# A change to a kernel

A Trainium2 kernel in raw Bass. Each change is traced through the code before it is run; then its result is given, and at the end why.

## The inputs

From the reference program:

~~~python
D_MODEL = 1024
BATCH = 1
SEQ = 256
DEPTH = 2
GRID_W = 64
D_MIX = D_MODEL
GROUP_W = D_MIX // 4
HEAD_DIM = 64
CONV_A_WIDTH = 31
GQA_HEADS = GROUP_W // HEAD_DIM
GQA_KV_HEADS = 2
CHUNK = 128
SGU_GROUPS = GROUP_W // HEAD_DIM
SGU_GROUP_DIM = GROUP_W // SGU_GROUPS
MLA_HEADS = GROUP_W // HEAD_DIM
MLA_Q_LORA = 3 * D_MODEL // 16
MLA_KV_LORA = D_MODEL // 8
MLA_NOPE = 64
MLA_ROPE = 32
MLA_V = GROUP_W // MLA_HEADS
Q_BLOCK = 128
ROPE_THETA = 10000.0
D_FF = 2816
FFN_CONV_WIDTH = 3
DEEPNORM_ALPHA = (2 * DEPTH) ** 0.25
DEEPNORM_BETA = (8 * DEPTH) ** -0.25
LN_EPS = 1e-5
RMS_EPS = 1e-6
SPLIT_SIZES = (2 * GROUP_W,
               GQA_HEADS * HEAD_DIM,
               GQA_KV_HEADS * HEAD_DIM,
               GQA_KV_HEADS * HEAD_DIM,
               2 * GROUP_W,
               MLA_Q_LORA,
               MLA_KV_LORA,
               MLA_ROPE)
D_IN_PROJ = sum(SPLIT_SIZES)
FFN_RESIDUAL = 0.5
SSD_HEADS = 16
SSD_HEAD_DIM = 64
SSD_GROUPS = 2
BLOCK = 128
def setup_inputs(seed=0):
    out = dict(first_inputs(seed))
    for name, value in second_inputs(seed + 1).items():
        if name != "x":
            out[name + "_2"] = value
    return out
def setup_inputs(seed=0):
    import zlib
    import numpy as np
    out = dict(_drawn_inputs(seed))
    spreads = {}
    factors = {'conv_a_b': 6.826,
     'ln_a_g': 8.0,
     'ln_a_b': 8.0,
     'qk_norm_q': 8.0,
     'qk_norm_k': 8.0,
     'sgu_ln_g': 8.0,
     'sgu_ln_b': 8.0,
     'sgu_b': 8.0,
     'mla_q_norm': 8.0,
     'mla_kv_norm': 8.0,
     'ffn_conv_b': 5.047,
     'mem_norm_2': 7.318,
     'mem_knorm_2': 8.0,
     'ssd_conv_b_2': 3.876,
     'attn_bqkv_2': 4.558,
     'attn_qnorm_2': 7.924,
     'attn_knorm_2': 8.0,
     'attn_sinks_2': 117.503,
     'attn_bo_2': 4.145,
     'xattn_norm_2': 8.0,
     'xattn_qnorm_2': 8.0}
    for name, (base, spread) in spreads.items():
        noise = np.random.default_rng([zlib.crc32(name.encode()), seed]).standard_normal(out[name].shape)
        drawn = base * np.exp(spread * noise) if base else spread * noise
        out[name] = __import__('jax').numpy.asarray(drawn.astype(out[name].dtype))
    for name, factor in factors.items():
        out[name] = (out[name] * factor).astype(out[name].dtype)
    return out
~~~

## The kernel

This version passes the check below. Parts that the changes do not touch are left out, as marked.

~~~python
from contextlib import ExitStack
import numpy as np
import concourse.bass as bass
from concourse import mybir
ALU = mybir.AluOpType
ACT = mybir.ActivationFunctionType
F32 = mybir.dt.float32
F32R = mybir.dt.float32r
AX_X = mybir.AxisListType.X
P = 128
T = 256
TT = T // P
D = 1024
KT = D // P
HALF = 512
DFF = 2816
CHUNK_F = 256
NCHUNK = DFF // CHUNK_F
# ... lines 19 to 29 left out
TURNS = (NCHUNK - 1) // 2
# ... lines 31 to 42 left out
    at, out = 0, {}
# ... lines 44 to 51 left out
        at, w = cols[name]
# ... lines 53 to 95 left out
        at, w = cols[name]
# ... lines 97 to 109 left out
    for part in range(3):
# ... lines 111 to 127 left out
        at = 0
# ... lines 129 to 167 left out
class Count:
    def __init__(self):
        self.value, self.per, self.turn, self.start = {}, {}, None, {}
    def next(self, sem, k=1):
        key = id(sem)
        self.value[key] = self.value.get(key, 0) + k
        if self.turn is None:
            return self.value[key]
        assert key in self.per, "a semaphore that the loop doesn't declare"
        return self.turn * self.per[key] + self.value[key]
    def enter(self, turn, per):
        self.turn, self.per = turn, {id(s): k for s, k in per}
        self.start = {k: self.value.get(k, 0) for k in self.per}
    def leave(self, turns):
        for k, per in self.per.items():
            assert self.value.get(k, 0) - self.start[k] == per, "signals per turn"
            self.value[k] = self.start[k] + per * turns
        self.turn, self.per = None, {}
class Names:
    def __init__(self):
        self.fills = [0] * 8
        self.of = {}
# ... lines 190 to 192 left out
        self.of[name] = (bank, self.fills[bank])
        return self.fills[bank]
def attention_heads(kind, buf, l=0):
    heads = []
    if kind == "gqa":
        for h in range(4):
            r, kv = 64 * (h % 2), h // 2
            q, k, v = buf["q"], buf["k"], buf["v"]
            heads.append(dict(
# ... lines 202 to 205 left out
                scale=0.125, h=h))
    elif kind == "mla":
        for h in range(4):
            q, k, v = buf["q"], buf["k"], buf["v"]
            r = 64 * (h % 2)
            heads.append(dict(
# ... lines 212 to 215 left out
                scale=96.0 ** -0.5, h=h))
# ... lines 217 to 228 left out
def mixed_block_kernel(nc, inp, consts, mem_dram, out, upto=None):
# ... lines 230 to 234 left out
    with ExitStack() as ctx:
        def sb(name, shape, dt=F32):
            return ctx.enter_context(nc.sbuf_tensor(name, shape, dt))
        def sem(name):
            return ctx.enter_context(nc.semaphore(name))
        bank = [ctx.enter_context(nc.psum_tensor(f"bank{b}", [P, HALF], F32)) for b in range(8)]
# ... lines 241 to 254 left out
        par = sb("par", [P, ngroups, P])
# ... lines 256 to 278 left out
        def carve(phase, *dims, at=None):
            n = int(np.prod(dims))
            a = top.get(phase, 0) if at is None else at
            assert a + n <= WORK, (phase, a + n)
            if at is None:
                top[phase] = a + n
            v = work[:, a:a + n]
            if len(dims) == 2:
                return v.rearrange("p (a b) -> p a b", a=dims[0])
            if len(dims) == 3:
                return v.rearrange("p (a b c) -> p a b c", a=dims[0], b=dims[1])
            return v
        f_raw = carve("ffn", 2, HALF)
        f_silu = carve("ffn", 2, HALF)
        f_gate = carve("ffn", 2, 2, T)
# ... lines 294 to 299 stand in the diff
        top["mixer"] = top["ssd"] = top["swa"] = top["xat"] = top["att"]
        gate_a = carve("mixer", HALF, at=0)
        a_pad = carve("mixer", 2, T + 2 * PAD_A)
        a_acc = carve("mixer", 2, T)
        g_raw = carve("mixer", 3, T)
        a_sq = g_raw[:, 0:2, :]
        a_sd = g_raw[:, 2, :]
        g_prob = carve("mixer", 2, HALF, at=top["mixer"])
        g_sq = carve("mixer", 3, T)
        g_sd = carve("mixer", 3, T)
        g_q = carve("mixer", 2, T)
# ... lines 311 to 359 left out
        w_pt = carve("swa", 2, 3 * P, at=FFN_TOP + 1024)
# ... lines 361 to 380 left out
        m_turned = carve("values", KT, T, at=FFN_TOP)
# ... lines 382 to 391 left out
        def par_col(name, i=0):
            g, at, _ = prow[name]
            return par[:, g, at + i:at + i + 1]
# ... lines 395 to 403 left out
        bank_full = [sem(f"bank_full{b}") for b in range(8)]
        bank_drained = [sem(f"bank_drained{b}") for b in range(8)]
# ... lines 406 to 411 left out
        x_in = sem("x_in")
        memx_in = sem("memx_in")
        wide_in = sem("wide_in")
        wide_used = sem("wide_used")
        x_done = sem("x_done")
        small_in = sem("small_in")
        z_ready = sem("z_ready")
        sd_ready = sem("sd_ready")
        var_ready = sem("var_ready")
        center_ready = sem("center_ready")
# ... lines 422 to 427 stand in the diff
        anorm_ready = sem("anorm_ready")
        branch_a = sem("branch_a")
        sq_ready = sem("sq_ready")
        sq_added = sem("sq_added")
        query_squared = sem("query_squared")
        headsd_ready = sem("headsd_ready")
        norm_ready = sem("norm_ready")
        rot_ready = sem("rot_ready")
        rounded = sem("rounded")
        max_ready = sem("max_ready")
# ... lines 438 to 457 left out
        vec_step = sem("vec_step")
# ... lines 459 to 476 left out
        RESIDUAL |= {("ffn", l): (f"conv{l}", None) for l in range(2)}
        VALUES_SAVED = {key: 16 * (4 + n) for n, key in enumerate(VALUE_JOBS)}
# ... lines 479 to 517 left out
        SMALL_AT, at = {}, 0
# ... lines 519 to 550 left out
        def _(pe):
            seen = Count()
            mm = pe.matmul
            def claim(b, name):
                n = names.claim(b, name)
                if n >= 2:
                    pe.wait_ge(bank_drained[b], n - 1)
                return bank[b]
            def taken(name):
                b, n = names.of[name]
                pe.wait_ge(bank_drained[b], n)
# ... lines 562 to 571 left out
            class First:
                def __init__(self):
                    self.due = True
                def __call__(self, ins):
                    if self.due:
                        ins.then_inc(unit_passed, 1)
                    self.due = False
                    return ins
# ... lines 580 to 615 left out
            def pair_fm(unit, b, name):
                w = weights(unit, (KT, 256))
                dst = claim(b, name)
                both_tiles(dst, w, First()).then_inc(bank_full[b], 1)
# ... lines 620 to 655 left out
            def turn_parts(src, tag, before, value):
# ... lines 657 to 660 left out
                else:
                    pe.wait_ge(value_in, 32 * (list(VALUE_JOBS).index(value) + 1))
# ... lines 663 to 678 left out
            def finish_rows(tag, bank_done):
# ... lines 680 to 684 left out
                def part(tt, h):
# ... lines 686 to 746 left out
            def start():
# ... lines 748 to 767 left out
                token_major(claim(3, "memv5")[:, 0:256], w, 0, 0, 256, First()).then_inc(bank_full[3], 1)
# ... lines 769 to 779 left out
            def norm(tag, l):
                if tag in ("mix", "ffn", "mix_norm_2"):
                    turn_parts(z, f"{tag}{l}", RESIDUAL[tag, l][0], (tag, l) if (tag, l) in VALUE_JOBS else None)
            def ffn_any(tag, prev, scaled):
# ... lines 784 to 787 left out
                def split_unit(k, turns, a):
                    pe.wait_ge(unit_split, q0 + k + 1 if turns is None else turns * 6 + q0 + k + 1)
                    return [w[:, (q0 + k) % RING, :].rearrange("p (a b) -> p a b", a=a) for w in (w_hi, w_lo)]
                def up_pair(k, b, turns):
                    w = split_unit(k, turns, KT)
                    both_tiles(bank[b], w, First()).then_inc(bank_full[b], 1)
                claim(0, f"{tag}.g0")
                up_pair(0, 0, None)
                claim(2, f"{tag}.u0")
                up_pair(1, 2, None)
# ... lines 798 to 805 left out
                def down(k, c, turns, last=False):
                    pe.wait_ge(act_split, have + c + 1 if turns is None else turns * 2 + have + c + 1)
                    w = split_unit(k, turns, 2)
                    first = First()
# ... lines 810 to 823 left out
                def tile_halves(b, w, j, first):
                    for k in range(KT):
                        first(mm(bank[b][:, :], w[0][:, k, P * j:P * j + P],
                                 xt_both[:, k, :, :].rearrange("p v t -> p (v t)"), start=k == 0, stop=False))
                    for k in range(KT):
                        ins = mm(bank[b][:, 0:T], w[1][:, k, P * j:P * j + P], xt_hi[:, k, :], start=False,
                                 stop=k == KT - 1)
                    ins.then_inc(bank_full[b], 1)
                base = {b: names.fills[b] for b in range(4)}
                with pe.Fori(0, TURNS, 1) as i:
                    for c in (1, 2):
                        k = 2 + 3 * (c - 1)
                        if scaled:
                            for banks, kk in (((1, 3), k), ((0, 2), k + 1)):
                                w, first = split_unit(kk, i, KT), First()
                                for j, b in enumerate(banks):
# ... lines 840 to 848 stand in the diff
                        if scaled:
                            for j, b in enumerate(banks):
# ... lines 851 to 859 stand in the diff
                ffn_any(f"{kind}.{l}", "ffn1" if (kind, l) == ("ffn1", 0) else f"{kind}_norm_2{l}", True)
            def convffn(l):
                ffn_any(f"conv{l}", f"mix{l}", False)
            def attention(heads, tag, behind={}, query=None, between=lambda: None):
                def scores(h, d):
                    if query is not None:
                        taken(query(h))
                    b = (0, 1, 6, 7)[h]
                    claim(b, f"{tag}.s{h}")
                    for t in range(TT):
# ... lines 870 to 884 left out
                def values(h, d):
# ... lines 886 to 891 left out
                    for c, v in enumerate(d["v"]):
# ... lines 893 to 909 left out
            def mixer(l):
# ... lines 911 to 917 left out
                first = First()
# ... lines 919 to 1115 left out
            def ssd():
# ... lines 1117 to 1121 left out
                feature_major(bank[0][0:16, 0:T], w, 0, 16, First()).then_inc(bank_full[0], 1)
# ... lines 1123 to 1388 left out
        def _(act):
            seen = Count()
            def step(ins):
                ins.then_inc(act_step, 1)
                act.wait_ge(act_step, seen.next(act_step))
            def full(name):
                b, n = names.of[name]
                act.wait_ge(bank_full[b], n)
                return bank[b]
            def taken(name):
                b, n = names.of[name]
                act.wait_ge(bank_drained[b], n)
            def drained(name, ins):
                ins.then_inc(bank_drained[names.of[name][0]], 1)
            def copy(dst, src):
                return act.activation(dst, src, ACT.Copy)
            split_next = [0]
            def split():
                q = split_next[0]
                split_next[0] += 1
                slot, value, begun, n = split_waits(q)
                act.wait_ge(landed[slot], value)
                if begun is not None:
                    act.wait_ge(unit_passed, begun)
                copy(w_hi[:, q % RING, 0:n], raw[:, slot, 0:n]).then_inc(hi_ready, 1)
            def split_in_loop(tag, k, turn):
                q = place[f"{tag}.gate0"][3] + k
                slot, value, begun, n = split_waits(q)
                act.wait_ge(landed[slot], turn * 32 + value)
                act.wait_ge(unit_passed, turn * 6 + begun)
                copy(w_hi[:, q % RING, :], raw[:, slot, :]).then_inc(hi_ready, 1)
            def take_stream(tag, gain, bias=None):
                for k in range(KT):
# ... lines 1422 to 1425 left out
                    if bias is None:
                        act.activation(xt_hi[:, k, :], src, ACT.Identity, scale=gain(k),
                                       bias=0.0).then_inc(xhi_ready, 1)
# ... lines 1429 to 1439 left out
            def start():
# ... lines 1441 to 1444 left out
                for tt in range(TT):
                    step(act.activation(z[:, tt, :], memx[:, tt, :], ACT.Square, accum_out=st[:, tt:tt + 1]))
                    act.activation(st[:, 2 + tt:3 + tt], st[:, tt:tt + 1], ACT.Sqrt, scale=1.0 / D,
                                   bias=eps[:, 1:2]).then_inc(sd_ready, 1)
                def take_parameters(first, n):
                    b = full(f"par{first}")
                    drained(f"par{first}", copy(par[:, first:first + n, :], b[:, 0:P * n]))
# ... lines 1452 to 1456 left out
                def key(j):
                    b = full(f"memk{j}")
                    drained(f"memk{j}", copy(mem_k[:, 2 * j:2 * j + 2, :], b[:, :]))
# ... lines 1460 to 1468 left out
                for tt in range(TT):
                    act.wait_ge(var_ready, seen.next(var_ready))
                    act.activation(sd[:, tt:tt + 1], mv[:, tt, 1:2], ACT.Sqrt, bias=eps[:, 0:1]).then_inc(sd_ready, 1)
# ... lines 1472 to 1477 left out
                drained("memv4", copy(mem_v[:, :, 0:256], b[:, :]))
# ... lines 1479 to 1481 left out
                drained("memv5", copy(mem_v[:, 0, 256:512], b[:, 0:256]))
# ... lines 1483 to 1488 left out
            def deviation(tag, h):
                b = full(f"{tag}.ms{h}")
                drained(f"{tag}.ms{h}", act.activation(x_sd[:, h, :], b[:, 0:T], ACT.Sqrt, bias=eps[:, 1:2]))
            def value_copy(tag, l):
                if (tag, l) in VALUE_JOBS:
                    b = full(f"{tag}{l}.value")
                    act.wait_ge(mem_out, VALUES_SAVED[tag, l] - 16)
                    drained(f"{tag}{l}.value", copy(v_out, b[:, 0:256]))
            def norm(tag, l):
                if tag in ("mix", "ffn"):
                    for tt in range(TT):
                        act.wait_ge(var_ready, seen.next(var_ready))
                        act.activation(sd[:, tt:tt + 1], mv[:, tt, 1:2], ACT.Sqrt,
                                       bias=eps[:, 0:1]).then_inc(sd_ready, 1)
# ... lines 1503 to 1516 left out
                def deviations(t0, t1):
                    act.activation(sd[:, t0:t1], st[:, t0:t1], ACT.Sqrt, scale=1.0 / D,
                                   bias=eps[:, 1:2]).then_inc(sd_ready, 1)
# ... lines 1520 to 1534 left out
            def after_ffn(tag):
                split_next[0] += 6 * TURNS
                if split_next[0] < len(split_order):
                    split()
            def ffn(kind, l):
                tag = f"{kind}.{l}"
                def copy_halves(what, c, turn):
                    for j in range(2):
                        b, n = names.of[f"{tag}.{what}{c}.{j}"]
                        act.wait_ge(bank_full[b], turn * 2 + n)
                        copy(f_low[:, "gu".index(what), j, :], bank[b][:, T:2 * T]).then_inc(half_copied, 1)
                def silu(c):
                    act.activation(f_silu[:, c % 2, :], f_gate[:, c % 2, :, :], ACT.Silu).then_inc(silu_ready, 1)
# ... lines 1548 to 1551 left out
                drained(f"{tag}.rb", copy(rb[:, :], b[:, 0:T]))
                taken(f"{tag}.g0")
                silu(0)
                with act.Fori(0, TURNS, 1) as i:
                    seen.enter(i, [(gate_scaled, 2)])
                    for c in (1, 2):
                        split_in_loop(tag, 3 * c + 1, i)
                        copy_halves("g", c, i)
                        split_in_loop(tag, 3 * c + 2, i)
                        act.wait_ge(gate_scaled, seen.next(gate_scaled))
                        silu(c)
                        copy_halves("u", c, i)
                        split_in_loop(tag, 3 * c + 3, i)
                    seen.leave(TURNS)
                after_ffn(tag)
# ... lines 1567 to 1597 stand in the diff
                    d = heads[h]
                    if d["last"]:
                        g = sum(e["last"] for e in heads[:h])
                        b = full(f"{tag}.o{g}")
                        if len(d["v"]) == 2:
                            drained(f"{tag}.o{g}", copy(mix[:, d["tile"]:d["tile"] + 2, :], b[:, :]))
                        else:
                            drained(f"{tag}.o{g}", copy(mix[:, d["tile"], :], b[:, 0:T]))
                for h, d in enumerate(heads):
                    act.wait_ge(max_ready, seen.next(max_ready))
                    b = full(f"{tag}.s{h}")
                    for t in range(TT):
                        at, n = d["at"][t], d["keys"][t]
                        scale = qscale[:, h, t:t + 1] if d["scale"] is None else d["scale"]
                        ins = act.activation(prob[:, h % 2, at:at + n], b[:, at:at + n], ACT.Exp,
                                             scale=scale, bias=nmax[:, h % 2, t:t + 1],
# ... lines 1614 to 1625 left out
            def turned_probs(h, heads, tag):
                b = full(f"{tag}.p{h}")
                n = sum(heads[h]["keys"])
                drained(f"{tag}.p{h}", copy(prob_t[:, h % 2, 0:n], b[:, 0:n]))
            def mixer(l):
# ... lines 1631 to 1638 left out
                drained(f"{t}.q", act.activation(g_raw[:, 0:2, :], b[:, :], ACT.Copy, scale=par_col("qk_norm_q", l)))
# ... lines 1640 to 1642 left out
                copy(g_raw[:, 2, :], b[:, 0:T])
                drained(f"{t}.kv", copy(g_v[:, :, :], b[:, T:2 * T]))
# ... lines 1645 to 1647 left out
                act.activation(m_c[:, 0, :], b[:, 0:T], ACT.Copy, scale=par_col("mla_q_norm", 2 * l))
                act.activation(m_c[0:64, 1, :], b[0:64, T:2 * T], ACT.Copy, scale=par_col("mla_q_norm", 2 * l + 1)[0:64])
                k = full(f"{t}.kms")
                drained(f"{t}.kms", act.activation(g_sd[:, 2, :], k[:, 0:T], ACT.Sqrt, bias=eps[:, 1:2]))
                k = full(f"{t}.qss")
                drained(f"{t}.qss", act.activation(g_dev.rearrange("p a b -> p (a b)"), k[:, 0:8], ACT.Sqrt, scale=64.0,
                                                   bias=eps[:, 2:3]))
# ... lines 1655 to 1659 left out
                copy(m_c[:, 2, :], b[:, 0:T])
                drained(f"{t}.ckv", copy(m_kr[64:96, :], b[64:96, T:2 * T]))
                b = full(f"{t}.cms")
                act.activation(m_sd[:, 1, :], b[:, 0:T], ACT.Sqrt, scale=1.0 / 128, bias=eps[:, 1:2])
                drained(f"{t}.cms", act.activation(m_dev[:, :], b[:, T:T + TT], ACT.Sqrt, scale=0.5, bias=eps[:, 3:4]))
                def exponentials(p, parts=(0, 1)):
                    if 0 in parts:
                        act.wait_ge(max_ready, seen.next(max_ready))
                    for i in parts:
                        b = full(f"{t}.s{p}{i}")
                        for tt in range(TT):
                            scale = g_qs[:, 2 * p + i, tt:tt + 1] if p < 2 else m_qs[:, tt:tt + 1]
# ... lines 1672 to 1675 left out
                def turned_pair(p):
                    for i in range(2):
                        b = full(f"{t}.p{p}{i}")
                        drained(f"{t}.p{p}{i}", copy(prob_t[:, i, :], b[:, :]))
                def result(p):
# ... lines 1681 to 1684 left out
                    copy(act_hi[:, 0, p % 2, :], b[:, 0:T]).then_inc(rounded, 1)
# ... lines 1686 to 1688 left out
                def deviation_a():
                    b = full(f"{t}.avar")
                    drained(f"{t}.avar", act.activation(a_dev[:, :], b[:, 0:TT], ACT.Sqrt, bias=eps[:, 0:1]))
                def activate_a():
                    act.wait_ge(anorm_ready, seen.next(anorm_ready))
                    for j in range(2):
                        ins = act.activation(mix[:, j, :], a_acc[:, j, :], ACT.Silu,
                                             scale=par_col("ln_a_g", 2 * l + j), bias=par_col("ln_a_b", 2 * l + j))
# ... lines 1697 to 1704 left out
                drained(f"{t}.sw", copy(sgu_wt[:, :, :], b[:, :]))
                b = full(f"{t}.mr")
                copy(m_qr, b[:, 0:T]).then_inc(turned_ready, 1)
# ... lines 1708 to 1710 left out
                drained(f"{t}.mq", copy(m_qn[:, :, :], b[:, :]))
                result(0)
                b = full(f"{t}.mk")
                drained(f"{t}.mk", copy(m_kn[:, :, :], b[:, :]))
                b = full(f"{t}.mv")
                drained(f"{t}.mv", copy(m_v[:, :, :], b[:, :]))
                act.wait_ge(var_ready, seen.next(var_ready))
                act.activation(sd[:, 0:TT], mv[:, :, 1], ACT.Sqrt, bias=eps[:, 0:1]).then_inc(sd_ready, 1)
# ... lines 1719 to 1735 left out
            def ssd():
# ... lines 1737 to 1744 left out
                def turned_inputs(tt):
                    for h in range(2):
                        b = full(f"sxt{tt}{h}")
                        drained(f"sxt{tt}{h}", copy(s_xtok[:, tt, HALF * h:HALF * h + HALF], b[:, :]))
# ... lines 1749 to 1751 left out
                def gate_input(j):
                    b = full(f"sz{j}")
                    drained(f"sz{j}", copy(s_z[:, :, 256 * j:256 * j + 256], b[:, :]))
                def squares(g):
                    for tt in range(TT):
# ... lines 1757 to 1761 left out
                        act.activation(st[:, 16 + i:17 + i], st[:, 8 + i:9 + i], ACT.Sqrt,
                                       scale=1.0 / HALF, bias=eps[:, 1:2]).then_inc(sd_ready, 1)
                split()
                for j in range(6):
                    split()
                    b = full(f"sx{j}")
                    for e in range(2):
                        k = 2 * j + e
                        ins = act.activation(s_x[:, k, :], b[:, T * e:T * e + T], ACT.Identity,
                                             scale=par_col("ssd_conv_w_2", 36 + k), bias=par_col("ssd_conv_b_2", k))
# ... lines 1772 to 1775 left out
                drained("sdtt", copy(s_acst[0:16, :], b[0:16, 0:T]))
# ... lines 1777 to 1790 left out
                drained("sbt", copy(s_btok[:, :, :], b[:, 0:2 * P]))
# ... lines 1792 to 1796 left out
                for g in range(2):
                    b = full(f"sst{g}")
                    drained(f"sst{g}", copy(s_state[:, g, :], b[:, :]))
# ... lines 1800 to 1819 left out
                act.activation(s_z[:, :, :], s_z[:, :, :], ACT.Silu).then_inc(zgate_ready, 1)
                for k in range(4):
                    b = full(f"spo{k}")
                    for j in range(2):
                        ins = act.activation(mix[:, 8 + 2 * k + j, :], b[:, T * j:T * j + T], ACT.Copy,
                                             scale=par_col("pool_scale_2", 2 * k + j))
# ... lines 1826 to 1830 left out
                for b in (0, 2):
                    full(f"sy.t{b}")
                    for j in range(2):
                        k = 4 * (b // 2) + 2 * j
                        ins = act.activation(mix[:, k, :], bank[b][:, T * j:T * j + T], ACT.Identity,
                                             scale=par_col("ssd_norm_2", k))
                    drained(f"sy.t{b}", ins)
                out_rows(6)
            def activate_xbc(j):
                taken(f"sx{j}")
                act.activation(s_x[:, 2 * j:2 * j + 2, :], s_x[:, 2 * j:2 * j + 2, :], ACT.Silu).then_inc(xbc_ready, 1)
            def swa():
                def keys():
                    b = full("w4")
                    for i in range(2):
                        ins = act.activation(w_q[:, 8 + i, :], b[:, T * i:T * i + T], ACT.Identity,
                                             bias=par_col("attn_bqkv_2", 8 + i))
# ... lines 1848 to 1850 left out
                def key_deviation():
                    b = full("wms")
                    drained("wms", act.activation(w_sq[:, 0:2, :], b[:, :], ACT.Sqrt, bias=eps[:, 1:2]))
                def queries(j):
                    b = full(f"w{j}")
                    for i in range(2):
                        k = 2 * j + i
                        ins = act.activation(w_sq[:, 2 + 2 * (j % 2) + i, :], b[:, T * i:T * i + T], ACT.Square,
                                             bias=par_col("attn_bqkv_2", k))
                    ins.then_inc(sq_ready, 1)
                    for i in range(2):
                        k = 2 * j + i
                        ins = act.activation(w_q[:, k, :], b[:, T * i:T * i + T], ACT.Identity,
                                             scale=par_col("attn_qnorm_2"), bias=w_gained[:, k:k + 1])
                    drained(f"w{j}", ins)
                def deviations(j):
                    b = full(f"wss{j}")
                    part = w_sd[:, 2 * j:2 * j + (2 if j < 2 else 4), :, :].rearrange("p a b c -> p (a b c)")
                    drained(f"wss{j}", act.activation(part, b[:, 0:8 if j < 2 else 16], ACT.Sqrt, scale=64.0,
                                                      bias=eps[:, 2:3]))
                def exponentials(p):
                    act.wait_ge(max_ready, seen.next(max_ready))
                    for e in range(2):
                        for tt, n, at in ((0, P, 0), (1, T, P)):
                            part = w_prob[:, 2 * (p % 3) + e, at:at + n]
                            act.activation(part, part, ACT.Exp, scale=w_qs[:, p, e, tt:tt + 1],
                                           bias=w_nmax[:, p % 2, e, tt:tt + 1],
                                           accum_out=w_expsum[:, p % 2, e, tt:tt + 1])
                    for e in range(2):
                        ins = act.activation(w_sinkexp[:, p % 2, e, :], w_nmax[:, p % 2, e, :], ACT.Exp,
                                             bias=w_sink[:, 0, 2 * p + e:2 * p + e + 1])
# ... lines 1882 to 1934 left out
            def xattn(l):
                split()
                for j in range(4):
# ... lines 1938 to 1941 left out
                    for c in range(2):
                        ins = act.activation(x_q[:, 2 * j + c, :], b[:, T * c:T * c + T], ACT.Copy,
                                             scale=par_col("xattn_qnorm_2", 2 * l + c))
# ... lines 1945 to 1953 left out
        def _(dve):
            seen = Count()
            def step(ins):
                ins.then_inc(vec_step, 1)
                dve.wait_ge(vec_step, seen.next(vec_step))
            def full(name):
                b, n = names.of[name]
                dve.wait_ge(bank_full[b], n)
                return bank[b]
            def taken(name):
                b, n = names.of[name]
                dve.wait_ge(bank_drained[b], n)
            def drained(name, ins):
                ins.then_inc(bank_drained[names.of[name][0]], 1)
            def stt(out, in0, scalar, in1, op0, op1):
                return dve.scalar_tensor_tensor(out=out, in0=in0, scalar=scalar, in1=in1, op0=op0, op1=op1)
            def tt_(out, in0, in1, op):
                return dve.tensor_tensor(out=out, in0=in0, in1=in1, op=op)
# ... lines 1972 to 1979 left out
            def split():
                q = split_next[0]
                split_next[0] += 1
                slot, _, _, n = split_waits(q)
                dve.wait_ge(hi_ready, q + 1)
                tt_(w_lo[:, q % RING, 0:n], raw[:, slot, 0:n], w_hi[:, q % RING, 0:n].bitcast(F32),
                    ALU.subtract).then_inc(unit_split, 1)
            def split_half(i):
# ... lines 1988 to 1990 left out
                part = slice(n * i, n * i + n)
# ... lines 1992 to 1995 left out
            def split_in_loop(tag, k, turn):
                q = place[f"{tag}.gate0"][3] + k
                slot = split_waits(q)[0]
                dve.wait_ge(hi_ready, turn * 6 + q + 1)
                tt_(w_lo[:, q % RING, :], raw[:, slot, :], w_hi[:, q % RING, :].bitcast(F32),
                    ALU.subtract).then_inc(unit_split, 1)
# ... lines 2002 to 2018 left out
            def take_stream(tag, gain, biased=False):
                if biased:
                    for pair in range(4):
                        part, b = slice(2 * pair, 2 * pair + 2), 2 * (pair // 2)
# ... lines 2023 to 2045 left out
            def stats_half(tt, h, src):
                dve.bn_stats(bn[:, tt, h, :], src[:, HALF * h:HALF * h + HALF]).then_inc(vec_step, 1)
                seen.next(vec_step)
            def aggregate(tt):
                dve.wait_ge(vec_step, seen.next(vec_step, 0))
# ... lines 2051 to 2106 left out
            def residual(tag, l, tt, h):
                name, factor = RESIDUAL[tag, l]
                b = full(f"{name}.{tt}{h}")
                part = x[:, tt, HALF * h:HALF * h + HALF]
# ... lines 2111 to 2127 left out
            def layer_norm(tag, l):
# ... lines 2129 to 2155 left out
                if (tag, l) == ("ffn", 1):
                    dve.wait_ge(wide_in, 32 * 5)
                    dve.wait_ge(z_ready, seen.next(z_ready, 3))
                    for tt in range(TT):
                        step(tt_(x[:, tt, :], z[:, tt, :], wide[:, 0, :], ALU.mult))
                        tt_(x[:, tt, :], x[:, tt, :], wide[:, 1, :], ALU.add).then_inc(wide_used, 1)
# ... lines 2162 to 2174 left out
            def deferred_norm(tag, l):
# ... lines 2176 to 2185 left out
                if tag == "xattn_norm_2":
                    step(dve.tensor_scalar(vcol[:, :], st[:, 0:TT], RMS_EPS / D, RMS_EPS * RMS_EPS, ALU.mult, ALU.add))
# ... lines 2188 to 2191 left out
            def after_ffn(tag):
                split_next[0] += 6 * TURNS
                if split_next[0] < len(split_order):
                    split_late.append(True)
            def ffn(kind, l):
                tag = f"{kind}.{l}"
                def first_gate():
                    b = full(f"{tag}.g0")
                    drained(f"{tag}.g0", tt_(f_gate[:, 0, :, :], two(b[:, :]), spread(rb[:, :], 2), ALU.mult))
                def first_product():
                    dve.wait_ge(silu_ready, seen.next(silu_ready))
                    b = full(f"{tag}.u0")
                    drained(f"{tag}.u0", tt_(f_raw[:, 0, :], f_silu[:, 0, :], b[:, :], ALU.mult))
                    taken(f"{tag}.u0")
                    split_operand(0, two(f_raw[:, 0, :]))
                def add_halves(dst, what, c, turn):
                    for j in range(2):
                        b, n = names.of[f"{tag}.{what}{c}.{j}"]
                        dve.wait_ge(bank_full[b], turn * 2 + n)
                        dve.wait_ge(half_copied, seen.next(half_copied))
                        tt_(dst[:, c % 2, j, :], bank[b][:, 0:T], f_low[:, "gu".index(what), j, :],
                            ALU.add).then_inc(bank_drained[b], 1)
                def halves_added(what, c, turn):
                    for j in range(2):
                        b, n = names.of[f"{tag}.{what}{c}.{j}"]
                        dve.wait_ge(bank_drained[b], turn * 2 + n)
                def gate(c, turn):
                    add_halves(f_gate, "g", c, turn)
                    halves_added("g", c, turn)
                    tt_(f_gate[:, c % 2, :, :], f_gate[:, c % 2, :, :], spread(rb[:, :], 2),
                        ALU.mult).then_inc(gate_scaled, 1)
                def chunk(c, turn):
                    add_halves(f_up, "u", c, turn)
                    halves_added("u", c, turn)
                    dve.wait_ge(silu_ready, seen.next(silu_ready))
                    step(tt_(two(f_raw[:, c % 2, :]), two(f_silu[:, c % 2, :]), f_up[:, c % 2, :, :], ALU.mult))
                    split_operand(c % 2, two(f_raw[:, c % 2, :]))
# ... lines 2229 to 2234 left out
                with dve.Fori(0, TURNS, 1) as i:
                    seen.enter(i, [(vec_step, 4), (silu_ready, 2), (half_copied, 8)])
                    for c in (1, 2):
                        split_in_loop(tag, 3 * c + 1, i)
                        gate(c, i)
                        split_in_loop(tag, 3 * c + 2, i)
                        chunk(c, i)
                        split_in_loop(tag, 3 * c + 3, i)
                    seen.leave(TURNS)
                after_ffn(tag)
# ... lines 2245 to 2283 stand in the diff
                def maxima(h):
                    d = heads[h]
                    b = full(f"{tag}.s{h}")
                    step(dve.tensor_reduce(rmax[:, h % 2, :], two(b[:, :]), AX_X, ALU.max))
                    if d["scale"] is None:
                        stt(nmax[:, h % 2, :], rmax[:, h % 2, :], -1.0, qscale[:, h, :],
                            ALU.mult, ALU.mult).then_inc(max_ready, 1)
                        return
                    dve.tensor_scalar(nmax[:, h % 2, :], rmax[:, h % 2, :], -d["scale"], None,
                                      ALU.mult).then_inc(max_ready, 1)
                def finish(h):
# ... lines 2295 to 2297 left out
                    for t in range(TT):
                        part = prob[:, h % 2, d["at"][t]:d["at"][t] + d["keys"][t]]
                        ins = dve.tensor_scalar(part, part, rsum[:, h % 2, t:t + 1], None, ALU.mult)
# ... lines 2301 to 2308 left out
            def mixer(l):
# ... lines 2310 to 2312 left out
                def bias_rows(tt):
                    return tt_(x[:, tt, :], x[:, tt, :], wide[:, 1, :], ALU.add)
# ... lines 2315 to 2323 left out
                for j in range(2):
                    dve.tensor_scalar(a_acc[:, j, :], a_pad[:, j, 0:T], par[:, g, j:j + 1],
                                      par_col("conv_a_b", 2 * l + j), ALU.mult, ALU.add).then_inc(vec_step, 1)
                done = seen.next(vec_step, 2)
                def taps(tap0, turns, done):
                    with dve.Fori(0, turns, 1) as i:
                        for k in range(2):
                            for j in range(2):
                                dve.wait_ge(vec_step, i * 4 + done - 1 + 2 * k + j)
                                stt(a_acc[:, j, :], a_pad[:, j, bass.ds(i * 2 + tap0 + k, T)],
                                    par[:, g, bass.ds(i * 4 + 2 * (tap0 + k) + j, 1)], a_acc[:, j, :],
                                    ALU.mult, ALU.add).then_inc(vec_step, 1)
                    done = seen.next(vec_step, 4 * turns)
                    dve.wait_ge(vec_step, done)
                    return done
                def more_taps(tap0, turns):
                    taps(tap0, turns, seen.next(vec_step, 0))
                split()
                taps(1, 2, done)
# ... lines 2343 to 2364 left out
                tt_(g_k[:, :, :], g_k[:, :, :], g_sd[:, 0:2, :], ALU.add).then_inc(rot_ready, 1)
# ... lines 2366 to 2382 left out
                def finish(p):
# ... lines 2384 to 2387 left out
                    for i in range(2):
                        for tt in range(TT):
                            part = pair_prob[slot][:, i, T * tt:T * tt + T]
# ... lines 2391 to 2410 left out
                def latent_rope():
# ... lines 2412 to 2417 left out
                    tt_(m_r[:, :, :], m_r[:, :, :], m_t[:, :, :], ALU.add).then_inc(rot_ready, 1)
# ... lines 2419 to 2436 left out
                def scale_a():
# ... lines 2438 to 2441 left out
                    dve.sem_inc(anorm_ready, 1)
# ... lines 2443 to 2486 left out
            def ssd():
                split()
                for j in range(6):
# ... lines 2490 to 2492 left out
                    for lag in (1, 2, 3):
                        for e in range(2):
                            k = 2 * j + e
                            part = s_x[:, k, lag:T]
# ... lines 2497 to 2505 left out
                drained("sdt", tt_(two(s[0]), two(b[:, 0:32]), spread(s_head[:, 0, :], 2), ALU.add))
                taken("sdt")
                stt(s[1], s[0], -1.0, s[0], ALU.mult, ALU.min).then_inc(dt_step, 1)
                dve.wait_ge(dt_exp, seen.next(dt_exp))
                dve.tensor_scalar(s[3], s[2], 1.0, None, ALU.add).then_inc(dt_step, 1)
# ... lines 2511 to 2559 left out
                def product(hp):
                    dve.wait_ge(seg_exp, seen.next(seg_exp))
                    e = 2 * (hp % 4)
                    tt_(s_m[:, e:e + 2, :], two(s_seg[:, hp % 2, :]), spread(s_cb[:, hp // 4, :], 2),
                        ALU.mult).then_inc(m_ready, 1)
# ... lines 2565 to 2653 left out
            def swa():
# ... lines 2655 to 2659 left out
                def query_scales(j):
                    taken(f"wss{j}")
                    n = 2 if j < 2 else 4
                    part = slice(2 * j, 2 * j + n)
# ... lines 2664 to 2686 left out
                def finish(p):
# ... lines 2688 to 2691 left out
                    for e in range(2):
                        for tt, n, at in ((0, P, 0), (1, T, P)):
                            part = w_prob[:, 2 * (p % 3) + e, at:at + n]
# ... lines 2695 to 2773 left out
            def step(ins):
                ins.then_inc(pool_step, 1)
                pool.wait_ge(pool_step, seen.next(pool_step))
            def full(name):
                b, n = names.of[name]
                pool.wait_ge(bank_full[b], n)
# ... lines 2780 to 3069 left out
~~~

## The check

Each version is built for the chip and then run in the instruction-level simulator with its race detector on. The run must end, and the outputs must be finite and agree with the reference within bounds. A version can fail by a data race, a semaphore race, a deadlock, NaN or inf, wrong values, a read of memory that it has not written, or a refusal by the build. The simulator fills memory that was never written with NaN and refuses most reads of bytes that still belong to an earlier tile. The race detector takes semaphore waits and drains, with what follows from them, as order. Queue order serves between TensorE's matmuls and transposes, except in the row-tile case below; on another engine it does not order a compute instruction's write after an earlier compute instruction's read, whatever the distance. It also counts as data races, when nothing orders them, two engines on one PSUM bank and 32-partition quadrant, reads included; two matmuls from different row tiles of one tiling mode into one bank and quadrant; and two Pool instructions in which different Q7 cores both read or both write the same 16 partitions, the cores being counted from each operand's start partition. A wait on an engine's compute instruction covers its earlier compute instructions. Most reads of SBUF or PSUM bytes last written under another tensor's name are refused, padding included.

## Change 1, to the kernel above

~~~diff
--- before.py
+++ after.py
@@ -294,6 +294,7 @@
         f_up = carve("ffn", 2, 2, T)
         FFN_TOP = top["ffn"]
         f_low = carve("ffn", 2, 2, T, at=FFN_TOP)
+        f_sum = carve("ffn", 2, 2, T, at=FFN_TOP + 1024)
         top["att"] = FFN_TOP
         prob = carve("att", 2, HALF)
         prob_t = carve("att", 2, HALF)
@@ -422,6 +423,8 @@
         silu_ready = sem("silu_ready")
         gate_scaled = sem("gate_scaled")
         half_copied = sem("half_copied")
+        halves_summed = sem("halves_summed")
+        gate_tapped = sem("gate_tapped")
         conv_ready = sem("conv_ready")
         ars_ready = sem("ars_ready")
         asq_ready = sem("asq_ready")
@@ -840,9 +843,11 @@
                                     pe.wait_ge(bank_drained[b], i * 2 + base[b] + c - 1)
                                     tile_halves(b, w, j, first)
                         else:
-                            for b, kk in ((c % 2, k), (2 + c % 2, k + 1)):
-                                pe.wait_ge(bank_drained[b], base[b] + i)
-                                up_pair(kk, b, i)
+                            for banks, kk in (((1, 0), k), ((3, 2), k + 1)):
+                                w, first = split_unit(kk, i, KT), First()
+                                for j, b in enumerate(banks):
+                                    pe.wait_ge(bank_drained[b], i * 2 + base[b] + c - 1)
+                                    tile_halves(b, w, j, first)
                         down(k + 2, c - 1, i)
                 for c in (1, 2):
                     for banks, what in (((1, 3), "g"), ((0, 2), "u")):
@@ -851,9 +856,9 @@
                                 names.of[f"{tag}.{what}{c}.{j}"] = (b, base[b] + c)
                                 names.fills[b] = base[b] + 2 * TURNS
                         else:
-                            b = (0 if what == "g" else 2) + c % 2
-                            names.of[f"{tag}.{what}{c}"] = (b, base[b] + 1)
-                            names.fills[b] = base[b] + TURNS
+                            for j, b in enumerate((1, 0) if what == "g" else (3, 2)):
+                                names.of[f"{tag}.{what}{c}.{j}"] = (b, base[b] + c)
+                                names.fills[b] = base[b] + 2 * TURNS
                 down(len(unit_names) - 1, NCHUNK - 1, None, last=True)
                 seen.next(act_split, NCHUNK)
             def ffn(kind, l):
@@ -1567,31 +1572,46 @@
             def convffn(l):
                 tag = f"conv{l}"
                 cw, cb = prow[f"ffn_conv_w{l}a"][0], prow[f"ffn_conv_w{l}b"][0]
-                def center(c, name, dst, tile0, turn):
-                    b, n = names.of[name]
-                    act.wait_ge(bank_full[b], n if turn is None else turn + n)
+                def center(c, j, src, dst, tile0, turn):
+                    t = tile0 + 2 * c + j
+                    at = bass.ds(44 + t, 1) if turn is None else bass.ds(turn * 4 + 44 + t, 1)
+                    ins = act.activation(dst[:, c % 2, j, :], src, ACT.Identity,
+                                         scale=par[:, cw, at], bias=par[:, cb, at])
+                    ins.then_inc(center_ready, 1)
+                def copy_half(what, c, j, turn):
+                    b, n = names.of[f"{tag}.{what}{c}.{j}"]
+                    act.wait_ge(bank_full[b], turn * 2 + n)
+                    copy(f_low[:, "gu".index(what), j, :], bank[b][:, T:2 * T]).then_inc(half_copied, 1)
+                def sum_center(what, c, j, dst, tile0, turn):
+                    act.wait_ge(halves_summed, seen.next(halves_summed))
+                    center(c, j, f_sum[:, "gu".index(what), j, :], dst, tile0, turn)
+                def silu(c):
+                    act.activation(f_silu[:, c % 2, :], f_gate[:, c % 2, :, :], ACT.Silu).then_inc(silu_ready, 1)
+                split()
+                split()
+                for what, dst, tile0 in (("g", f_gate, 0), ("u", f_up, 22)):
+                    b = full(f"{tag}.{what}0")
                     for j in range(2):
-                        t = tile0 + 2 * c + j
-                        at = bass.ds(44 + t, 1) if turn is None else bass.ds(turn * 4 + 44 + t, 1)
-                        ins = act.activation(dst[:, c % 2, j, :], bank[b][:, T * j:T * j + T], ACT.Identity,
-                                             scale=par[:, cw, at], bias=par[:, cb, at])
-                    ins.then_inc(center_ready, 1)
-                def chunk(c, turn):
-                    center(c, f"{tag}.g{c}", f_gate, 0, turn)
-                    center(c, f"{tag}.u{c}", f_up, 22, turn)
-                    if turn is not None:
-                        split_in_loop(tag, 3 * c + 3, turn)
-                    b, n = names.of[f"{tag}.g{c}"]
-                    act.wait_ge(bank_drained[b], n if turn is None else turn + n)
-                    act.activation(f_silu[:, c % 2, :], f_gate[:, c % 2, :, :], ACT.Silu).then_inc(silu_ready, 1)
-                split()
-                split()
-                chunk(0, None)
+                        center(0, j, b[:, T * j:T * j + T], dst, tile0, None)
+                taken(f"{tag}.g0")
+                silu(0)
                 with act.Fori(0, TURNS, 1) as i:
+                    seen.enter(i, [(halves_summed, 8), (gate_tapped, 2)])
                     for c in (1, 2):
                         split_in_loop(tag, 3 * c + 1, i)
+                        copy_half("g", c, 0, i)
+                        copy_half("g", c, 1, i)
                         split_in_loop(tag, 3 * c + 2, i)
-                        chunk(c, i)
+                        sum_center("g", c, 0, f_gate, 0, i)
+                        sum_center("g", c, 1, f_gate, 0, i)
+                        copy_half("u", c, 0, i)
+                        act.wait_ge(gate_tapped, seen.next(gate_tapped))
+                        silu(c)
+                        sum_center("u", c, 0, f_up, 22, i)
+                        copy_half("u", c, 1, i)
+                        sum_center("u", c, 1, f_up, 22, i)
+                        split_in_loop(tag, 3 * c + 3, i)
+                    seen.leave(TURNS)
                 after_ffn(tag)
             def attention(heads, tag, behind={}):
                 def result(h):
@@ -2245,39 +2265,54 @@
             def convffn(l):
                 tag = f"conv{l}"
                 wa, wb = prow[f"ffn_conv_w{l}a"][0], prow[f"ffn_conv_w{l}b"][0]
-                steps_per_chunk = 4
-                def taps(c, name, dst, tile0, turn):
-                    dve.wait_ge(center_ready, seen.next(center_ready))
-                    b, n = names.of[name]
+                steps_per_chunk = 7
+                def taps(c, j, src, dst, tile0, turn):
+                    if turn is not None:
+                        dve.wait_ge(center_ready, seen.next(center_ready))
                     for g, side in ((wa, 0), (wb, 1)):
-                        for j in range(2):
-                            t = tile0 + 2 * c + j
-                            w = par[:, g, bass.ds(t, 1) if turn is None else bass.ds(turn * 4 + t, 1)]
-                            part = dst[:, c % 2, j, 1:T] if side == 0 else dst[:, c % 2, j, 0:T - 1]
-                            src = bank[b][:, T * j:T * j + T - 1] if side == 0 else bank[b][:, T * j + 1:T * j + T]
-                            ins = stt(part, src, w, part, ALU.mult, ALU.add)
+                        t = tile0 + 2 * c + j
+                        w = par[:, g, bass.ds(t, 1) if turn is None else bass.ds(turn * 4 + t, 1)]
+                        part = dst[:, c % 2, j, 1:T] if side == 0 else dst[:, c % 2, j, 0:T - 1]
+                        ins = stt(part, src[:, 0:T - 1] if side == 0 else src[:, 1:T], w, part, ALU.mult, ALU.add)
                         if side == 0:
                             step(ins)
-                    ins.then_inc(bank_drained[b], 1)
-                def chunk(c, turn):
-                    taps(c, f"{tag}.g{c}", f_gate, 0, turn)
-                    taps(c, f"{tag}.u{c}", f_up, 22, turn)
-                    b, n = names.of[f"{tag}.u{c}"]
-                    dve.wait_ge(bank_drained[b], n if turn is None else turn + n)
+                    return ins
+                def summed(what, c, j, turn):
+                    b, n = names.of[f"{tag}.{what}{c}.{j}"]
+                    dve.wait_ge(half_copied, seen.next(half_copied))
+                    tt_(f_sum[:, "gu".index(what), j, :], bank[b][:, 0:T], f_low[:, "gu".index(what), j, :],
+                        ALU.add).then_inc(bank_drained[b], 1)
+                    dve.wait_ge(bank_drained[b], turn * 2 + n)
+                    dve.sem_inc(halves_summed, 1)
+                def product(c):
                     dve.wait_ge(silu_ready, seen.next(silu_ready))
                     step(tt_(two(f_raw[:, c % 2, :]), two(f_silu[:, c % 2, :]), f_up[:, c % 2, :, :], ALU.mult))
                     split_operand(c % 2, two(f_raw[:, c % 2, :]))
-                    if turn is not None:
-                        split_in_loop(tag, 3 * c + 3, turn)
-                split()
-                split()
-                chunk(0, None)
+                split()
+                split()
+                for what, dst, tile0 in (("g", f_gate, 0), ("u", f_up, 22)):
+                    b = full(f"{tag}.{what}0")
+                    dve.wait_ge(center_ready, seen.next(center_ready, 2))
+                    taps(0, 0, b[:, 0:T], dst, tile0, None)
+                    drained(f"{tag}.{what}0", taps(0, 1, b[:, T:2 * T], dst, tile0, None))
+                taken(f"{tag}.u0")
+                product(0)
                 with dve.Fori(0, TURNS, 1) as i:
-                    seen.enter(i, [(center_ready, 4), (silu_ready, 2), (vec_step, 2 * steps_per_chunk)])
+                    seen.enter(i, [(center_ready, 8), (silu_ready, 2), (vec_step, 2 * steps_per_chunk),
+                                   (half_copied, 8)])
                     for c in (1, 2):
                         split_in_loop(tag, 3 * c + 1, i)
+                        summed("g", c, 0, i)
+                        summed("g", c, 1, i)
                         split_in_loop(tag, 3 * c + 2, i)
-                        chunk(c, i)
+                        taps(c, 0, f_sum[:, 0, 0, :], f_gate, 0, i)
+                        taps(c, 1, f_sum[:, 0, 1, :], f_gate, 0, i).then_inc(gate_tapped, 1)
+                        summed("u", c, 0, i)
+                        taps(c, 0, f_sum[:, 1, 0, :], f_up, 22, i)
+                        summed("u", c, 1, i)
+                        step(taps(c, 1, f_sum[:, 1, 1, :], f_up, 22, i))
+                        product(c)
+                        split_in_loop(tag, 3 * c + 3, i)
                     seen.leave(TURNS)
                 after_ffn(tag)
             def attention(heads, tag, behind={}):
~~~

### Trace

1. Hunks in order.
- Buffers: `f_sum = carve("ffn", 2, 2, T, at=FFN_TOP + 1024)`, 1024 floats of `work`.
- Semaphores: `halves_summed` and `gate_tapped` are added.
- PE loop: the unscaled branch replaces `up_pair` by `split_unit` plus `tile_halves`, with banks (1, 0) for the gate and (3, 2) for up.
- Names: entries become `.g{c}.{j}` and `.u{c}.{j}`, with 2 * TURNS fills per bank.
- ACT `convffn`: it copies the right half of each bank to `f_low`, then forms the center tap from `f_sum`.
- DVE `convffn`: it sums the halves into `f_sum`, runs taps from there, signals, and forms the product. `steps_per_chunk` goes from 4 to 7, `center_ready` per turn from 4 to 8, and `half_copied` is declared at 8.

2. Space. `f_raw`, `f_silu`, `f_gate` and `f_up` take 1024 floats each, so FFN_TOP = 4096. `f_low` covers 4096 to 5119 and `f_sum` 5120 to 6143. `m_turned` has KT * T = 2048 floats at FFN_TOP and ends at the same 6144, under the same `assert a + n <= WORK`. The new carve fits, and it does not overlap `f_low`.

3. PE, turn 0, c = 1. k = 2. The gate unit goes to bank 1 with j = 0, then bank 0 with j = 1, waiting on `i * 2 + base[b] + c - 1` = base[b]. base[0] includes the g0 claim, so bank 0 waits for the DVE drain of g0. Unit 3 goes to bank 3, then bank 2, which waits for u0's drain. At c = 2 the wait is base + 1; in turn 2 at c = 1 it is base + 4; in the last turn (4) at c = 2 it is base + 9. Fills end at base + 10 = `base[b] + 2 * TURNS`. The names use `enumerate((1, 0))` and `enumerate((3, 2))`, which agree in both j and bank. One `First()` serves two banks, so `unit_passed` still gains one per unit, six per turn with the two downs.

4. Do the matmuls form the right sum? `tile_halves` opens the whole bank with `start=k == 0` at 512 columns: high weight times high input in 0:T, high weight times low input in T:2T. Then low weight times high input is added to 0:T without start. The Trainium skill's PSUM page says a matmul without `first_mm` adds where bits are set, and they are set on those columns. Adding the two halves gives the three-term product. Each bank holds one group at a time.

5. ACT and DVE at turn 0, c = 1, counting from local zero.
- ACT: copy g0 (`half_copied` 1), copy g1 (2), split, wait `halves_summed` 1, center g0 (`center_ready` 1), wait 2, center g1 (2), copy u0 (3), wait `gate_tapped` 1, silu, wait 3, center u0, copy u1 (4), wait 4, center u1.
- DVE: sums g0 and g1 after `half_copied` 1 and 2, split, taps g0 after center 1, taps g1 after center 2 with `gate_tapped` 1, sum u0 after copy 3, taps u0 after center 3, sum u1 after copy 4, taps u1 after center 4, then the product after silu.
Could the two wait on each other? Each awaited event is earlier in the other queue than anything it depends on: copy u0 is issued before the gate wait, and DVE needs copy u1 only after releasing center u0. No cycle.

6. Do the loop declarations match? `halves_summed`: 4 per chunk, 8 per turn. `gate_tapped`: 2. `center_ready`: 8. `half_copied`: 8. `vec_step`: four taps calls with one `step` each, one `step(taps(...))`, the product's step, and `split_operand`. The scaled ffn declares `(vec_step, 4)` for two chunks with one printed step each, so `split_operand` takes one. That makes 4 + 1 + 1 + 1 = 7. Both asserts in `leave` hold.

7. Bank conflicts. In the loop DVE touches a bank only after `half_copied`, when ACT's copy out of that bank has completed. `bank_drained` rises on DVE's add, so PE refills after both readers. For chunk 0, DVE waits for two centers before any tap in that bank, and ACT then goes to bank 2. ACT's `taken(g0)` waits for the last gate tap before silu(0); DVE's `taken(u0)` precedes product(0).

8. Is `dve.sem_inc(halves_summed, 1)` a premature signal? The skill's PSUM page warns that a sequencer increment does not wait for engine completion. Here `dve.wait_ge(bank_drained[b], turn * 2 + n)` stands before it and waits for the add's own increment. At turn 0, c = 1 it needs base + 1, reached only by that add. The same wait orders the DVE write of `f_sum` before DVE's tap reads.

9. Reuse of buffers between chunks.
- `f_sum`: rewritten at chunk c + 1. ACT's reads ended, since taps waited on `center_ready`; DVE's own side-1 reads are closed by the final `step(...)` or the product's step.
- `f_low`: ACT's overwrite follows `halves_summed` for the add that read it.
- `f_gate[c % 2]`: ACT's center overwrites what silu(c - 2) read. Queue order is not enough, but DVE's product waited on `silu_ready` and the new `halves_summed` follows that.
- `f_up` and `f_silu`: their last reader is product(c - 2), which is stepped before later sums.
- The two side taps of one j overlap in `part`, with a step between. Side 1 of up j = 0 gets no signal, but the stepped last tap covers it.

10. Splits and operand storage. ACT and DVE both split 3c + 1, 3c + 2, 3c + 3 at the places the scaled ffn has them. `split_operand(c % 2)` overwrites an operand that down(c - 2) reads; DVE already saw chunk c's bank fill, and the PE issues that after down(c - 2). MATMULs complete in program order by the TensorE page. Operand legality: ACT reads SBUF with `[P, 1]` scale and bias; DVE's add has one PSUM and one SBUF input; the taps now have two SBUF tensors, both starting at partition 0.

11. Old tenants of 4096 to 6143. Until now `convffn` did not touch this range. `prob`, `prob_t` and `w_pt` belong to attention phases; for the mixer's, its out projection and the norm come before `convffn`, and bank waits follow their reads. `m_turned` is another matter: it lies in this range too. If it were still in use during `convffn`, it could race with `f_low` and `f_sum`. The lines that write and read it are left out, so no finding can be built on this.

12. Weighing. Counts, banks, names, signals and reuse all close on printed lines. The riskiest new access is the `f_low`/`f_sum` range shared with `m_turned`; inside the loop its reuse is closed by `halves_summed`, `center_ready` and the steps, while the lines that use `m_turned` are unseen. Should it fail, a data race there would be the first thing met. The forecast is a pass with that reservation.

Verdict before the run: it passes the check (chance of passing: 66 in 100).

### Result

The version passed the check. It also gave the right result on a Trainium2 chip.

## Why change 1 passed

A near version failed with a data race:

~~~text
PsumBankConflict: PSUM bank conflict (core 0): DVE READ(bank0) and the earlier Activation READ(bank0) both use PSUM bank 0, partitions 0-31, and nothing orders them: the earlier instruction is Activation instruction #133 and engine DVE is only synchronized with Activation instructions through #132.
Prior Instruction I-7269 : ACT Activation out=[dt.float32@work_set+2304:[[15104, 128], [1, 256]]] in=[dt.float32@bank0_set+256:[[512, 128], [1, 256]], dt.float32@par_set+685:[[1024, 128], [1, 1]], dt.float32@par_set+557:[[1024, 128], [1, 1]], 0] func=ActivationFunctionType.Identity  update:S[center_ready]++1
[cut]
~~~

From that version to this one:

~~~diff
--- before.py
+++ after.py
@@ -1574,10 +1574,9 @@
                 cw, cb = prow[f"ffn_conv_w{l}a"][0], prow[f"ffn_conv_w{l}b"][0]
                 def center(c, j, src, dst, tile0, turn):
-                    if True:
-                        t = tile0 + 2 * c + j
-                        at = bass.ds(44 + t, 1) if turn is None else bass.ds(turn * 4 + 44 + t, 1)
-                        ins = act.activation(dst[:, c % 2, j, :], src, ACT.Identity,
-                                             scale=par[:, cw, at], bias=par[:, cb, at])
-                        ins.then_inc(center_ready, 1)
+                    t = tile0 + 2 * c + j
+                    at = bass.ds(44 + t, 1) if turn is None else bass.ds(turn * 4 + 44 + t, 1)
+                    ins = act.activation(dst[:, c % 2, j, :], src, ACT.Identity,
+                                         scale=par[:, cw, at], bias=par[:, cb, at])
+                    ins.then_inc(center_ready, 1)
                 def copy_half(what, c, j, turn):
                     b, n = names.of[f"{tag}.{what}{c}.{j}"]
@@ -2269,5 +2268,6 @@
                 steps_per_chunk = 7
                 def taps(c, j, src, dst, tile0, turn):
-                    dve.wait_ge(center_ready, seen.next(center_ready))
+                    if turn is not None:
+                        dve.wait_ge(center_ready, seen.next(center_ready))
                     for g, side in ((wa, 0), (wb, 1)):
                         t = tile0 + 2 * c + j
@@ -2293,4 +2293,5 @@
                 for what, dst, tile0 in (("g", f_gate, 0), ("u", f_up, 22)):
                     b = full(f"{tag}.{what}0")
+                    dve.wait_ge(center_ready, seen.next(center_ready, 2))
                     taps(0, 0, b[:, 0:T], dst, tile0, None)
                     drained(f"{tag}.{what}0", taps(0, 1, b[:, T:2 * T], dst, tile0, None))
~~~

The easiest place to break is chunk 0. It still reads PSUM directly on both engines: `center(0, j, b[:, T * j:T * j + T], ...)` on ACT and `taps(0, 0, b[:, 0:T], ...)` on DVE share one bank. `dve.wait_ge(center_ready, seen.next(center_ready, 2))` holds DVE back until both centers of that bank have completed.

In the near version each `taps` call waited for one more `center_ready`. DVE's first tap on bank0 could then run after center j = 0, while center j = 1 was still reading. The message fits: the ACT instruction I-7269 reads `bank0_set+256`, writes `work_set+2304` (`f_gate`, 2048 + 256, j = 1) and is #133, while DVE was synchronized through #132. The DVE read is not printed; it is likely a side tap of j = 0. Disjoint columns do not help. By the message, and by the Trainium skill's PSUM page, which counts reads against reads, the unit is bank and quadrant.

In the loop, `summed` waits for `half_copied` before it reads the bank. Centers and taps then read `f_sum` in SBUF, so a wait per half is enough there.

The trace in hindsight. The forecast was right. Step 7 decided it: "DVE waits for two centers before any tap in that bank" is the line that the near version lacked. Steps 5, 6, 8 and 9 close the handshakes, counts and reuse; recounted, 8 `halves_summed`, 8 `half_copied`, 8 `center_ready`, 2 `gate_tapped` and 14 `vec_step` per turn hold, as do base + 4, base + 9 and base + 10. Step 11 rested on left-out lines for `m_turned` and partly for the attention tenants; the passing check reports no race on that range. Step 12 ranked that doubt as the riskiest access, whereas the near version broke in chunk 0's shared bank.

To carry over. When a wait for a group of ACT reads of one PSUM bank is split into a wait per half, check that the other engine's first access to that bank still follows the last ACT read, even when the columns differ. A prologue that reads PSUM directly needs this check apart from a loop that reads an SBUF copy.
